# A change to a kernel

A Trainium2 kernel in Tile for eight cores. Each change is traced through the code before it is run; then its result is given, and at the end why.

## The inputs

From the reference program:

~~~python
D_MODEL = 1024
BATCH = 1
SEQ = 512
DEPTH = 4
N_MIXERS = 3
N_ATTN_LAYERS = (DEPTH + 2) // 3
N_CONV_LAYERS = (DEPTH + 1) // 3
N_POOL_LAYERS = DEPTH // 3
N_HEADS = 8
HEAD_DIM = D_MODEL // N_HEADS // 2
ROT_DIM = HEAD_DIM // 4
ROPE_THETA = 500000.0
Q_BLOCK = 128
LAMBDA_STD = 0.1
CONV_WIDTH = 31
POOL_WINDOWS = (2, 4, 8, 16)
N_POOL_GROUPS = len(POOL_WINDOWS)
POOL_GROUP = D_MODEL // N_POOL_GROUPS
D_FF = int(math.ceil(8 * D_MODEL / 3 / 256) * 256)
ALPHA = float((2 * DEPTH) ** 0.25)
BETA = float((8 * DEPTH) ** -0.25)
LN_EPS = 1e-5
kernel_name = 'hybrid_diffattn_conformer_pool_deepnorm'
_drawn_inputs = setup_float32
def setup_float32(seed: int = 0) -> dict:
    key = jax.random.key(0)
    ks = jax.random.split(key, 24)
    D = D_MODEL
    f32 = jnp.float32
    nrm = lambda k, shape, s: jax.random.normal(k, shape, f32) * s
    return {
        'x': nrm(ks[0], (BATCH, SEQ, D), 1.0),
        'attn_wqkv': nrm(ks[1], (N_ATTN_LAYERS, D, 3 * D), D ** -0.5),
        'attn_wo': nrm(ks[2], (N_ATTN_LAYERS, D, D), BETA * D ** -0.5),
        'attn_lambda': nrm(ks[3], (N_ATTN_LAYERS, 4, HEAD_DIM), LAMBDA_STD),
        'attn_subln_g': 1.0 + nrm(ks[4], (N_ATTN_LAYERS, 2 * HEAD_DIM), 0.02),
        'conv_pw1_w': nrm(ks[5], (N_CONV_LAYERS, D, 2 * D), D ** -0.5),
        'conv_pw1_b': nrm(ks[6], (N_CONV_LAYERS, 2 * D), 0.02),
        'conv_dw_w': nrm(ks[7], (N_CONV_LAYERS, CONV_WIDTH, D), CONV_WIDTH ** -0.5),
        'conv_dw_b': nrm(ks[8], (N_CONV_LAYERS, D), 0.02),
        'conv_ln_g': 1.0 + nrm(ks[9], (N_CONV_LAYERS, D), 0.02),
        'conv_ln_b': nrm(ks[10], (N_CONV_LAYERS, D), 0.02),
        'conv_pw2_w': nrm(ks[11], (N_CONV_LAYERS, D, D), BETA * D ** -0.5),
        'conv_pw2_b': nrm(ks[12], (N_CONV_LAYERS, D), 0.02),
        'pool_w': nrm(ks[13], (N_POOL_LAYERS, N_POOL_GROUPS, POOL_GROUP, POOL_GROUP), BETA * POOL_GROUP ** -0.5),
        'pool_b': nrm(ks[14], (N_POOL_LAYERS, D), 0.02),
        'pool_scale': 1.0 + nrm(ks[15], (N_POOL_LAYERS, D), 0.1),
        'ffn_w13': nrm(ks[16], (DEPTH, D, 2 * D_FF), D ** -0.5),
        'ffn_w2': nrm(ks[17], (DEPTH, D_FF, D), BETA * D_FF ** -0.5),
        'ln1_g': 1.0 + nrm(ks[18], (DEPTH, D), 0.02),
        'ln1_b': nrm(ks[19], (DEPTH, D), 0.02),
        'ln2_g': 1.0 + nrm(ks[20], (DEPTH, D), 0.02),
        'ln2_b': nrm(ks[21], (DEPTH, D), 0.02),
    }
def setup_float32(seed=0):
    import zlib
    import numpy as np
    out = dict(_drawn_inputs(seed))
    spreads = {}
    factors = {'attn_lambda': 5.94,
     'attn_subln_g': 22.256,
     'conv_pw1_b': 8.0,
     'conv_dw_b': 8.0,
     'conv_ln_g': 24.937,
     'conv_ln_b': 23.495,
     'conv_pw2_b': 4.548,
     'pool_b': 4.57,
     'pool_scale': 3.584}
    for name, (base, spread) in spreads.items():
        noise = np.random.default_rng([zlib.crc32(name.encode()), seed]).standard_normal(out[name].shape)
        drawn = base * np.exp(spread * noise) if base else spread * noise
        out[name] = __import__('jax').numpy.asarray(drawn.astype(out[name].dtype))
    for name, factor in factors.items():
        out[name] = (out[name] * factor).astype(out[name].dtype)
    return out
def setup_inputs():
    return {k: jnp.asarray(v).astype(jnp.bfloat16) for k, v in setup_float32(0).items()}
~~~

## The kernel

This version passes the check below. Parts that the changes do not touch are left out, as marked.

~~~python
import math
import numpy as np
import ml_dtypes
import concourse.bass as bass
from concourse import mybir
G8 = [list(range(8))]
BF = mybir.dt.bfloat16
F32 = mybir.dt.float32
ALU = mybir.AluOpType
ACTF = mybir.ActivationFunctionType
AX = mybir.AxisListType
ET = mybir.EngineType
D = 1024
S = 512
HC = 352
DEPTH = 4
NT = 4
ALPHA = float((2 * DEPTH) ** 0.25)
EPS = 1e-5
R8 = ("core_a", "core_b", "hbm")
R4 = ("core_a", "core_b")
MT = [(0, 128), (128, 128), (256, 96)]
SEM = 0.15
WQ = (5.5, 7.0, 8.4)
ACT_LOAD = 1.28
LATE = {}
PEC = 1.0 / 1950.0
# ... lines 28 to 40 left out
def _tables():
# ... lines 42 to 47 left out
    blk = ((qq[:, None] % 16 == qq[None, :] % 16) / 1024.0).astype(np.float32)
# ... lines 49 to 54 left out
        for to in range(128):
# ... lines 56 to 65 left out
    cf = np.concatenate([ident, blk, rope.reshape(128, NT * 32)], 1).astype(np.float32)
    return dict(cb=cb, cf=cf, pm=pm.astype(bf))
class Plan:
    def __init__(self, banks, late):
# ... lines 70 to 72 left out
        self.stage = {}
        self.late = late
        self.table = None
        self.last = 0.0
    def add(self, gen):
        g = [gen, None]
        self._next(g, None)
        self.gens.append(g)
    def _next(self, g, val):
        try:
            g[1] = g[0].send(val)
        except StopIteration:
            g[1] = None
    def release(self, kind, i, t):
# ... lines 87 to 93 stand in the diff
                    continue
                opts, ready, prio, bank, emit = it
                if callable(ready):
                    ready = ready()
                    if ready == math.inf:
                        continue
                bi, bt = None, 0.0
                if bank:
                    fr = self.banks[bank]
                    bi = min(range(len(fr)), key=lambda i: fr[i])
# ... lines 104 to 110 stand in the diff
                    if e == "A" and self.table is None:
                        dur += ACT_LOAD
                    elif tab and tab != self.table:
                        dur += ACT_LOAD
# ... lines 115 to 127 stand in the diff
            if e == "A":
                self.table = tab or self.table or "exp"
            if bank:
                self.banks[bank][bi] = math.inf
            res = None
            if not dry:
                res = emit(e, bi) if bank else emit(e)
            self._next(g, (end + (0.05 if e == "PE" else 0.0), bi, res))
def kernel(tc, ins, outs):
# ... lines 137 to 140 left out
    V, A, PE, POOL = nc.vector, nc.scalar, nc.tensor, nc.gpsimd
    NB = 7
    plan = Plan({"F": NB, "H": 1}, LATE)
    def cp(e, o, i):
        if e == "V":
            V.tensor_copy(o, i)
        elif e == "A":
            A.copy(o, i)
        else:
            POOL.tensor_copy(o, i)
# ... lines 151 to 153 left out
    ):
        bankF = [pp_.tile([128, 512], F32, name=f"bk{i}") for i in range(NB)]
        bankH = [pp_.tile([128, 1024], BF, name="bkh")]
        tiles = {}
        def T(name, shape, dtype):
            if name not in tiles:
                tiles[name] = wp.tile(shape, dtype, name=name)
            return tiles[name]
# ... lines 162 to 164 left out
        identf, blk = cf[:, 0:128], cf[:, 128:256]
# ... lines 166 to 170 left out
        wo = [T(f"wo{j}", [128, 1024], BF) for j in range(2)]
        w13 = [T(f"w13_{l}", [128, 8, 2, HC], BF) for l in range(4)]
        w2 = [T(f"w2_{l}", [128, 3, 1024], BF) for l in range(4)]
# ... lines 174 to 176 left out
        rows = T("rows", [38, 128], BF)
# ... lines 178 to 180 left out
        pls = T("pls", [128, 128], BF)
        pm = T("pm", [128, 3, 128], BF)
        XT = [T(f"XT{t}", [128, 8, 128], BF) for t in range(NT)]
        RB = [T(f"RB{t}", [128, 8, 128], BF) for t in range(NT)]
        PR = [T(f"PR{t}", [128, 128], BF) for t in range(NT)]
        FIN = [XT[t][:].rearrange("f q p -> f (q p)") for t in range(NT)]
        STR = [T(f"STR{t}", [128, 8, 2], F32) for t in range(NT)]
        kT = [T(f"kT{j}", [128, 512], BF) for j in range(2)]
        vS = [T(f"vS{j}", [128, NT, 128], BF) for j in range(2)]
# ... lines 190 to 198 stand in the diff
        last_pe = [None]
        def mm(o, lhsT, rhs, start, stop, **kw):
            last_pe[0] = PE.matmul(o, lhsT, rhs, start=start, stop=stop, **kw)
        def tr(o, i, idn=None):
            last_pe[0] = PE.transpose(o, i, ident if idn is None else idn)
        SY, SC = nc.sync, nc.scalar
        SC.dma_start(out=cb[:], in_=tabs["cb"][:])
        SY.dma_start(out=xin[0][:], in_=ins["x"][0, 0:128, :])
        wqsrc = [ins["attn_wqkv"][j].rearrange("(t p) (s h c) -> p t s h c", p=128, s=3, h=8) for j in range(2)]
# ... lines 208 to 218 left out
        PD.dma_start(out=rows[36:38], in_=ins["attn_subln_g"][:])
        PD.dma_start(out=rows[0:31], in_=ins["conv_dw_w"][0])
        PD.dma_start(out=rows[31:32], in_=ins["conv_dw_b"][:])
# ... lines 222 to 224 left out
        for i, nm in enumerate(("ln1_g", "ln1_b", "ln2_g", "ln2_b")):
# ... lines 226 to 261 left out
        def weights():
            at = 11.0
            for dur, gap, fn in pieces():
                def emit(e, fn=fn):
# ... lines 266 to 275 left out
        nlam = T("nlam", [128, 2], F32)
        sg = T("sg", [128, 2], F32)
# ... lines 278 to 280 left out
        dwb, cg, cbeta, b1a = (rowsT[:, c:c + 1] for c in (31, 32, 33, 34))
        avail = {}
        def need(r, *names):
            return lambda: max([r] + [avail.get(n, math.inf) for n in names])
        def setup():
# ... lines 286 to 289 left out
            def e1(e):
                for j in range(2):
                    V.tensor_tensor(out=lprod[:, j], in0=lv[:, j, :, 0, :], in1=lv[:, j, :, 1, :], op=ALU.mult)
                V.tensor_reduce(out=lsum[:], in_=lprod[:], axis=AX.X, op=ALU.add)
                A.activation(lexp[:], lsum[:], ACTF.Exp)
                for j, i in ((0, 0), (1, 3)):
                    li = 0.8 - 0.6 * math.exp(-0.3 * i)
                    V.tensor_scalar(out=nlam[:, j:j + 1], in0=lexp[:, j, 1:2], scalar1=lexp[:, j, 0:1], scalar2=-li, op0=ALU.subtract, op1=ALU.add)
            end, _, _ = yield ([("V", 1.5)], 11.5, 0, None, e1)
            avail["nlam"] = end + SEM
            def e2(e, b):
                tr(bankH[0][:, 0:38], rows[:], ident[0:38, 0:38])
            end, b, _ = yield ([("PE", 0.14)], 10.0, 0, "H", e2)
            def e3(e):
                V.tensor_copy(rowsT[:], bankH[0][:, 0:38])
                V.tensor_scalar(out=hbg[:], in0=rowsT[:, 35:36], scalar1=0.5, scalar2=None, op0=ALU.mult)
                for j, i in ((0, 0), (1, 3)):
                    li = 0.8 - 0.6 * math.exp(-0.3 * i)
                    V.tensor_scalar(out=sg[:, j:j + 1], in0=rowsT[:, 36 + j:37 + j], scalar1=1.0 - li, scalar2=None, op0=ALU.mult)
# ... lines 309 to 316 left out
        def diags():
            for k in range(31):
                def e7(e, k=k):
# ... lines 320 to 324 left out
        def norms():
            for i in (0, 1, 4, 2, 3):
                n = 512 if i < 4 else 128
                rdy = (16.0, 34.0, 70.0, 105.0, 36.0)[i]
                def e4(e, bi, i=i, n=n):
                    mm(bankF[bi][:, 0:n], spread, lnr[:, 4 * i:4 * i + n // 128].rearrange("q l f -> q (l f)"), True, True)
                end, b, _ = yield ([("PE", n * PEC)], rdy, 3, "F", e4)
                def e5(e, b=b, i=i, n=n):
# ... lines 333 to 338 left out
        with tc.collective(replica_groups=G8, shared_outs=[t[:] for t in allb], sems=68) as cx:
            sems = list(cx.sems)
            def xfer(dst, src, ready, dma, **kw):
                def e1(e):
                    s = sems.pop(0)
                    inc = cx.remote_dma_broadcast_einops(dst, src, remote_sem=s, **kw)
                    cx.wait_inc(s, inc, acquire=[dst])
                end, _, _ = yield ([("P", 0.08)], ready + SEM, 0, None, e1)
                end, _, _ = yield ([("DMA", dma)], end + 0.4, 0, None, lambda e: None)
                return end + 0.4
            def to_xt(src, t, ready):
                def e1(e, b):
                    tr(bankH[b][:, 0:128], src)
                end, b, _ = yield ([("PE", 0.07)], ready + SEM, 0, "H", e1)
                sx = T(f"sx{t}", [128, 128], BF)
                def e2(e):
                    cp(e, sx[:], bankH[b][:, 0:128])
                end, _, _ = yield ([("V", 0.13), ("A", 0.16)], end + SEM, 0, None, e2)
                plan.release("H", b, end)
                return (yield from xfer(XT[t][:], sx[:].rearrange("f (q p) -> f q p", q=8), end, 0.73,
                                        repeat="R f q p -> S f q (R p)"))
            def first_xt(t):
                rdy = (3.2, 9.8, 11.0, 11.8)[t]
                def e1(e, b):
                    for k in range(8):
                        tr(bankH[b][:, k * 128:(k + 1) * 128], xin[t][:, k * 128:(k + 1) * 128])
                end, b, _ = yield ([("PE", 8 * 0.07)], rdy, 0, "H", e1)
                def e2(e):
                    V.tensor_copy(XT[t][:, 0:4].rearrange("f q p -> f (q p)"), bankH[b][:, 0:512])
                def e3(e):
                    A.copy(XT[t][:, 4:8].rearrange("f q p -> f (q p)"), bankH[b][:, 512:1024])
                end, _, _ = yield ([("V", 0.33)], end + SEM, 0, None, e2)
# ... lines 371 to 377 stand in the diff
                bs = []
                for hf in range(2):
                    def e1(e, b, hf=hf):
                        for m in range(nk):
                            mm(bankF[b][:], lhs(m), w_of(m)[:, hf * 512:(hf + 1) * 512], m == 0, m == nk - 1)
                    end, b, _ = yield ([("PE", nk * 512 * PEC)], ready + SEM, 1, "F", e1)
                    bs.append((end, b))
# ... lines 385 to 392 stand in the diff
            def add_up(t, ready):
                rb = RB[t]
                t1 = T(f"t1_{t}", [128, 4, 128], BF)
                t2 = T(f"t2_{t}", [128, 2, 128], BF)
                def e1(e):
                    V.tensor_tensor(out=t1[:], in0=rb[:, 0:4], in1=rb[:, 4:8], op=ALU.add)
                end, _, _ = yield ([("V", 0.34)], ready, 0, None, e1)
                def e2(e):
                    V.tensor_tensor(out=t2[:], in0=t1[:, 0:2], in1=t1[:, 2:4], op=ALU.add)
                end, _, _ = yield ([("V", 0.2)], end + 0.06, 0, None, e2)
                return end, [t2[:, 0], t2[:, 1]]
            def layer_norm(t, l, ready, terms, G, B, extra=None):
                lns = [f"ln{l}"]
                st = T(f"st{t}", [128, 2], F32)
                z = T(f"z{t}", [128, 128], F32)
                cur, sc = xb[t], ALPHA
                seq = ([extra] if extra is not None else []) + terms
                for i, tm in enumerate(seq):
                    last = i == len(seq) - 1
                    o = z if last else T(f"z{i}_{t}", [128, 128], F32)
                    def e1(e, o=o, cur=cur, sc=sc, tm=tm, last=last):
                        V.scalar_tensor_tensor(out=o[:], in0=cur, scalar=sc, in1=tm, op0=ALU.mult, op1=ALU.add,
                                               accum_out=st[:, 0:1] if last else None)
                    end, _, _ = yield ([("V", 0.2)], need(ready + 0.06, *(["ln4"] if tm is extra else [])), 0, None, e1)
                    ready = end
                    cur, sc = o[:], 1.0
                def e2(e):
                    sq = T(f"sq{t}", [128, 128], BF)
# ... lines 421 to 438 stand in the diff
                def e7(e):
                    V.scalar_tensor_tensor(out=y[:], in0=z[:], scalar=bankF[b][:, 0:1], in1=G, op0=ALU.subtract, op1=ALU.mult)
                end7, _, _ = yield ([("V", 0.27)], need(end5, *lns), 0, None, e7)
                plan.release("F", b, end7)
                def e8(e):
                    V.scalar_tensor_tensor(out=xb[t], in0=y[:], scalar=rs[:], in1=B, op0=ALU.mult, op1=ALU.add)
                end, _, _ = yield ([("V", 0.27)], max(end6, end7) + SEM, 0, None, e8)
                return end
# ... lines 447 to 476 stand in the diff
                for sidx in range(3):
                    def e1(e, b=None, sidx=sidx):
                        if sidx == 0:
                            qkb[0] = b
                        for k in range(8):
                            mm(bankF[qkb[0]][:, sidx * 128:(sidx + 1) * 128], XT[t][:, k, :], wqkv[j][:, k, sidx, :], k == 0, k == 7)
                    end, b, _ = yield ([("PE", 1024 * PEC)], max(ready, WQ[sidx] if j == 0 else 0.0), 1, "F" if sidx == 0 else None, e1)
                    if sidx == 0:
# ... lines 485 to 490 left out
                def e2(e):
                    A.copy(qk[:, :, 16:64], pv[:, :, 16:64])
                    A.copy(vS[j][:, t, :], bankF[b][:, 256:384])
                enda, _, _ = yield ([("A", 0.37)], end + SEM, 0, None, e2)
                def e3(e):
                    V.tensor_tensor(out=m1[:], in0=pv[:, :, 0:16], in1=rope[:, t, 0:16].unsqueeze(1).to_broadcast([128, 4, 16]), op=ALU.mult)
                    V.tensor_tensor(out=mr[:, :, 0:8], in0=pv[:, :, 8:16], in1=rope[:, t, 16:24].unsqueeze(1).to_broadcast([128, 4, 8]), op=ALU.mult)
                    V.tensor_tensor(out=mr[:, :, 8:16], in0=pv[:, :, 0:8], in1=rope[:, t, 24:32].unsqueeze(1).to_broadcast([128, 4, 8]), op=ALU.mult)
                    V.tensor_tensor(out=qk[:, :, 0:16], in0=m1[:], in1=mr[:], op=ALU.add)
                endv, _, _ = yield ([("V", 0.6)], end + SEM, 0, None, e3)
                plan.release("F", b, max(enda, endv))
                def e4(e, b):
                    qf = qk[:].rearrange("p g d -> p (g d)")
                    tr(bankH[b][:, 0:128], qf[:, 0:128])
                    tr(bankH[b][:, 128:256], qf[:, 128:256])
# ... lines 506 to 517 stand in the diff
                for m in range(2):
                    r = slice(64 * m, 64 * m + 64)
                    def e6(e, b, m=m, r=r):
                        mm(bankF[b][:, t * 128:nk], ident, maskb, True, False, skip_group_check=True)
                        mm(bankF[b][:, t * 128:nk], qT[r], kT[j][r, t * 128:nk], False, True, skip_group_check=True)
                        if t:
                            mm(bankF[b][:, 0:t * 128], qT[r], kT[j][r, 0:t * 128], True, True, skip_group_check=True)
                    end, b, _ = yield ([("PE", (nk + 128) * PEC)], end + SEM if m == 0 else end, 0, "F", e6)
                    sb.append((end, b))
                ends = []
# ... lines 528 to 549 stand in the diff
                        mm(o, pp[:, 0, kb * 128:(kb + 1) * 128], ident, True, False)
                        mm(o, pp[:, 1, kb * 128:(kb + 1) * 128], dg[:], False, True)
                end, b, _ = yield ([("PE", 2 * nk * PEC)], end + SEM, 0, "F", e10)
                aT = T(f"aT{t % 2}", [128, 4, 128], BF)
                def e11(e):
                    cp(e, aT[:, 0:t + 1].rearrange("p a b -> p (a b)"), bankF[b][:, 0:nk])
                end, _, _ = yield ([("V", 0.1 + nk / 960), ("A", 0.1 + nk / 1200)], end + SEM, 0, None, e11)
# ... lines 557 to 617 stand in the diff
                    def e5(e, b=None, ks=ks):
                        if b is not None:
# ... lines 620 to 627 stand in the diff
                    A.activation(c2[:, 1], bankF[b][:, 0:128], ACTF.Square, bias=dwb)
# ... lines 629 to 636 stand in the diff
                    cp(e, st[:], bankF[b][:, 0:2])
                end, _, _ = yield ([("V", 0.13), ("A", 0.1)], end + SEM, 0, None, e8)
# ... lines 639 to 674 stand in the diff
                end, _, _ = yield ([("A", 0.39, "silu")], end + SEM, 0, None, e14)
                return (yield from project(t, end, lambda m: ac[:], lambda m: pw2, 1))
            xw_done = {}
            def pool(t, ready):
                xs = T(f"xs{t}", [128, 2, 128], BF)
                xw = T(f"xw{t}", [128, 128], BF)
                def e1(e):
                    V.tensor_copy(xs[:], XT[t][:, bass.ds((pid // 2) * 2, 2), :])
                end, _, _ = yield ([("V", 0.25)], ready, 0, None, e1)
                def e2(e, b):
                    for h in range(2):
                        mm(bankF[b][:, 0:128], xs[:, h], plw[:, h], h == 0, h == 1)
                end, b, _ = yield ([("PE", 0.14)], end + SEM, 0, "F", e2)
                def e3(e):
                    cp(e, xw[:], bankF[b][:, 0:128])
                end, _, _ = yield ([("V", 0.2), ("A", 0.18)], end + SEM, 0, None, e3)
                plan.release("F", b, end)
                xw_done[t] = end
                def e4(e, b):
                    mm(bankF[b][:, 0:128], pm[:, 1 if t else 0], xw[:], True, t == 0)
                    if t:
                        mm(bankF[b][:, 0:128], pm[:, 2], tiles[f"xw{t - 1}"][:], False, True)
                end, b, _ = yield ([("PE", 0.14)], max(end, xw_done.get(t - 1, 0.0)) + SEM, 0, "F", e4)
                y = T(f"y_{t}", [128, 128], F32)
                yo = T(f"yo{t}", [128, 128], BF)
                def e5(e):
# ... lines 701 to 706 left out
            def chunk(t):
                end = yield from first_xt(t)
                for l in range(4):
# ... lines 710 to 729 left out
                    else:
                        end = yield from xfer(FIN[t], xb[t], end, 0.73, repeat="R (q p) f -> S (R p) (q f)", sizes={"q": 8, "p": 16})
                        def e1(e):
                            SY.dma_start(out=out[0, t * 128:(t + 1) * 128, :], in_=FIN[t])
# ... lines 734 to 742 left out
~~~

## The check

Each version is built for the chip and then run in the instruction-level simulator with its race detector on. The run must end, and the outputs must be finite and agree with the reference within bounds. A version can fail by a data race, a semaphore race, a deadlock, NaN or inf, wrong values, a read of memory that it has not written, or a refusal by the build. The simulator fills memory that was never written with NaN and refuses most reads of bytes that still belong to an earlier tile. Tile gives a tile its slot at its first write; tiles of one tag take their slots in the order in which the code first writes them, while other ready work may be reordered; a deadlock over slots is found when the kernel is built.

## Change 1, to the kernel above

~~~diff
--- before.py
+++ after.py
@@ -87,7 +87,7 @@
         self.banks[kind][i] = t + SEM
     def run(self, dry=False):
         while True:
-            best = None
+            cand = []
             for n, g in enumerate(self.gens):
                 it = g[1]
                 if it is None:
@@ -104,7 +104,7 @@
                     bt = fr[bi]
                     if bt == math.inf:
                         continue
-                off = self.late.get((n, self.stage.get(n, 0)), 0.0)
+                best = None
                 for opt in opts:
                     e, dur = opt[0], opt[1]
                     tab = opt[2] if len(opt) > 2 else None
@@ -115,13 +115,18 @@
                     st = max(self.free.get(e, 0.0), ready, bt)
                     if e == "PE" and st < 16.0:
                         dur *= 1.6
-                    key = (st + off + (0 if len(opts) == 1 else dur * 0.5), prio, ready, n)
-                    if best is None or key < best[0]:
-                        best = (key, g, e, st, dur, bank, bi, emit, tab)
-            if best is None:
+                    c = (st + (0 if len(opts) == 1 else dur * 0.5), st, e, dur, tab)
+                    if best is None or c < best:
+                        best = c
+                late = self.late.get((n, self.stage.get(n, 0)), 0.0)
+                cand.append((best, (prio + late, ready, n), g, bank, bi, emit))
+            if not cand:
                 assert all(g[1] is None for g in self.gens), "plan is stuck"
                 return
-            _, g, e, st, dur, bank, bi, emit, tab = best
+            first = min(cand, key=lambda c: (c[0][1], c[1]))
+            lim = first[0][1] + self.late.get("window", 0.0)
+            same = [c for c in cand if c[0][2] == first[0][2] and c[0][1] <= lim]
+            (_, st, e, dur, tab), (_, _, n), g, bank, bi, emit = min(same, key=lambda c: c[1])
             end = st + dur
             self.free[e] = end
             self.last = max(self.last, end)
@@ -190,9 +195,15 @@
         hcv = T("hcv", [128, 30 + 512], BF)
         diag = T("diag", [128, 31, 128], BF)
         ones_b = T("ones_b", [128, 1], BF)
+        epsr = T("epsr", [1, 4], F32)
+        avg_b = T("avg_b", [128, 1], BF)
         ones_f = T("ones_f", [128, 128], F32)
         mhalf = T("mhalf", [128, 1], F32)
         V.memset(ones_b[:], 1.0)
+        V.memset(epsr[:], 0.0)
+        V.memset(epsr[:, 1:2], EPS)
+        V.memset(epsr[:, 3:4], EPS / 8)
+        V.memset(avg_b[:], 1.0 / D)
         V.memset(ones_f[:], 1.0)
         V.memset(mhalf[:], -0.5)
         V.memset(hcv[:, 0:30], 0.0)
@@ -371,7 +382,7 @@
                 end2, _, _ = yield ([("A", 0.48)], end - 0.33, 0, None, e3)
                 plan.release("H", b, max(end, end2))
                 return max(end, end2)
-            def project(t, ready, lhs, w_of, nk):
+            def project(t, ready, lhs, w_of, nk, scale=None, sready=0.0):
                 sb = T(f"sb{t}", [128, 8, 128], BF)
                 sbf = sb[:].rearrange("p q f -> p (q f)")
                 done = []
@@ -385,8 +396,13 @@
                 for hf in range(2):
                     end, b = bs[hf]
                     def e2(e, b=b, hf=hf):
-                        cp(e, sbf[:, hf * 512:(hf + 1) * 512], bankF[b][:])
-                    end, _, _ = yield ([("V", 0.6), ("A", 0.5)], end + SEM, 0, None, e2)
+                        if scale is None:
+                            cp(e, sbf[:, hf * 512:(hf + 1) * 512], bankF[b][:])
+                        elif e == "V":
+                            V.tensor_scalar(out=sbf[:, hf * 512:(hf + 1) * 512], in0=bankF[b][:], scalar1=scale, scalar2=None, op0=ALU.mult)
+                        else:
+                            A.mul(sbf[:, hf * 512:(hf + 1) * 512], bankF[b][:], scale)
+                    end, _, _ = yield ([("V", 0.6), ("A", 0.48)], max(end, sready) + SEM, 0, None, e2)
                     plan.release("F", b, end)
                     done.append(end)
                 return (yield from xfer(RB[t][:], sb[:], max(done), 0.73, rearrange="R (S p) q f -> S (q p) R f"))
@@ -421,18 +437,16 @@
                     A.activation(sq[:], z[:], ACTF.Square, accum_out=st[:, 1:2])
                 end, _, _ = yield ([("A", 0.29)], ready + SEM, 0, None, e2)
                 def e3(e, b):
-                    mm(bankF[b][:, 0:2], blk, st[:], True, True)
+                    mm(bankF[b][:, 0:2], ones_f[0:1, :], epsr[:, 0:2], True, False)
+                    mm(bankF[b][:, 0:2], blk, st[:], False, True)
                 end, b, _ = yield ([("PE", 0.1)], end + SEM, 0, "F", e3)
-                m2 = T(f"m2_{t}", [128, 1], F32)
                 v = T(f"v_{t}", [128, 1], F32)
                 rs = T(f"rs_{t}", [128, 1], F32)
                 y = T(f"y_{t}", [128, 128], F32)
-                def e4(e):
-                    A.activation(m2[:], bankF[b][:, 0:1], ACTF.Square)
-                end4, _, _ = yield ([("A", 0.06)], end + SEM, 0, None, e4)
                 def e5(e):
-                    V.tensor_scalar(out=v[:], in0=bankF[b][:, 1:2], scalar1=m2[:], scalar2=EPS, op0=ALU.subtract, op1=ALU.add)
-                end5, _, _ = yield ([("V", 0.13)], end4 + SEM, 0, None, e5)
+                    V.scalar_tensor_tensor(out=v[:], in0=bankF[b][:, 0:1], scalar=bankF[b][:, 0:1], in1=bankF[b][:, 1:2],
+                                           op0=ALU.mult, op1=ALU.subtract, reverse1=True)
+                end5, _, _ = yield ([("V", 0.13)], end + SEM, 0, None, e5)
                 def e6(e):
                     POOL.tensor_tensor(out=rs[:], in0=v[:], in1=mhalf[:], op=ALU.pow)
                 end6, _, _ = yield ([("P", 0.5)], end5 + SEM, 0, None, e6)
@@ -447,30 +461,62 @@
             def ffn(t, l, ready):
                 hid = T(f"hid{t}", [128, 3, 128], BF)
                 sl = T(f"sl{t}", [128, 3, 128], BF)
-                b2 = []
-                for s in range(2):
-                    for mi, (c0, cn) in enumerate(MT):
-                        def e1(e, b=None, s=s, mi=mi, c0=c0, cn=cn):
-                            bk = bankF[b if mi == 0 else b2[s]]
-                            for k in range(8):
-                                mm(bk[0:cn, mi * 128:(mi + 1) * 128], w13[l][:, k, s, c0:c0 + cn], XT[t][:, k, :], k == 0, k == 7)
-                        end, b, _ = yield ([("PE", 1024 * PEC)], ready, 1, "F" if mi == 0 else None, e1)
+                sb = T(f"sb{t}", [128, 8, 128], BF)
+                sbf = sb[:].rearrange("p q f -> p (q f)")
+                bk = [None, None]
+                pk = [None, None]
+                def up(s, mi):
+                    c0, cn = MT[mi]
+                    def e1(e, b=None):
                         if mi == 0:
-                            b2.append(b)
-                    if s == 0:
-                        endg = end
-                bg, bu = b2
-                def e2(e):
-                    A.activation(sl[:, 0:2], bankF[bg][:, 0:256].rearrange("p (m c) -> p m c", m=2), ACTF.Silu)
-                    A.activation(sl[0:96, 2], bankF[bg][0:96, 256:384], ACTF.Silu)
-                ends, _, _ = yield ([("A", 0.42, "silu")], endg + SEM, 0, None, e2)
-                plan.release("F", bg, ends)
-                def e3(e):
-                    V.tensor_tensor(out=hid[:, 0:2], in0=sl[:, 0:2], in1=bankF[bu][:, 0:256].rearrange("p (m c) -> p m c", m=2), op=ALU.mult)
-                    V.tensor_tensor(out=hid[0:96, 2], in0=sl[0:96, 2], in1=bankF[bu][0:96, 256:384], op=ALU.mult)
-                endh, _, _ = yield ([("V", 0.54)], max(end, ends) + SEM, 0, None, e3)
-                plan.release("F", bu, endh)
-                return (yield from project(t, endh, lambda m: hid[0:MT[m][1], m], lambda m: w2[l][0:MT[m][1], m], 3))
+                            bk[s] = b
+                        for k in range(8):
+                            mm(bankF[bk[s]][0:cn, mi * 128:(mi + 1) * 128], w13[l][:, k, s, c0:c0 + cn], XT[t][:, k, :], k == 0, k == 7)
+                    end, b, _ = yield ([("PE", 1024 * PEC)], ready, 1, "F" if mi == 0 else None, e1)
+                    if mi == 0:
+                        pk[s] = b
+                    return end
+                def act(mi, end):
+                    cn = MT[mi][1]
+                    def e2(e):
+                        A.activation(sl[0:cn, mi], bankF[bk[0]][0:cn, mi * 128:(mi + 1) * 128], ACTF.Silu)
+                    end, _, _ = yield ([("A", 0.16, "silu")], end + SEM, 0, None, e2)
+                    return end
+                def mul(mi, end):
+                    cn = MT[mi][1]
+                    def e3(e):
+                        V.tensor_tensor(out=hid[0:cn, mi], in0=sl[0:cn, mi], in1=bankF[bk[1]][0:cn, mi * 128:(mi + 1) * 128], op=ALU.mult)
+                    end, _, _ = yield ([("V", 0.2)], end + SEM, 0, None, e3)
+                    return end
+                def down(hf, ms, end):
+                    def e1(e):
+                        for m in ms:
+                            cn = MT[m][1]
+                            mm(bankF[bk[hf]][:], hid[0:cn, m], w2[l][0:cn, m, hf * 512:(hf + 1) * 512], m == 0, m == 2)
+                    end, _, _ = yield ([("PE", len(ms) * 512 * PEC)], end + SEM, 1, None, e1)
+                    return end
+                def out_(hf, end):
+                    def e2(e):
+                        cp(e, sbf[:, hf * 512:(hf + 1) * 512], bankF[bk[hf]][:])
+                    end, _, _ = yield ([("V", 0.6), ("A", 0.48)], end + SEM, 0, None, e2)
+                    plan.release("F", pk[hf], end)
+                    return end
+                hd = []
+                g = yield from up(0, 0)
+                for mi in range(3):
+                    u = yield from up(1, mi)
+                    a = yield from act(mi, g)
+                    if mi < 2:
+                        g = yield from up(0, mi + 1)
+                        hd.append((yield from mul(mi, max(a, u))))
+                d = yield from down(0, (0,), max(hd[0], a))
+                hd.append((yield from mul(2, max(a, u))))
+                d = yield from down(0, (1,), hd[1])
+                d = yield from down(0, (2,), hd[2])
+                d1 = yield from down(1, (0, 1, 2), hd[2])
+                o0 = yield from out_(0, d)
+                o1 = yield from out_(1, d1)
+                return (yield from xfer(RB[t][:], sb[:], max(o0, o1), 0.73, rearrange="R (S p) q f -> S (q p) R f"))
             def attention(t, j, ready):
                 nk = (t + 1) * 128
                 qkb = [None]
@@ -506,12 +552,14 @@
                 end, b, _ = yield ([("PE", 0.14)], max(enda, endv) + SEM, 0, "H", e4)
                 qT = T(f"qT{t}", [128, 128], BF)
                 def e5(e):
-                    cp(e, qT[:], bankH[b][:, 0:128])
+                    if e == "V":
+                        V.tensor_scalar(out=qT[:], in0=bankH[b][:, 0:128], scalar1=0.125, scalar2=None, op0=ALU.mult)
+                    else:
+                        A.mul(qT[:], bankH[b][:, 0:128], 0.125)
                     cp(e, kT[j][:, t * 128:nk], bankH[b][:, 128:256])
                 end, _, _ = yield ([("V", 0.26), ("A", 0.32)], end + SEM, 0, None, e5)
                 plan.release("H", b, end)
                 pp = T(f"pp{t % 2}", [128, 2, 512], BF)
-                mx = T(f"mx{t}", [128, 2], F32)
                 nm = T(f"nm{t}", [128, 2], F32)
                 sm = T(f"sm{t}", [128, 2], F32)
                 sb = []
@@ -528,22 +576,24 @@
                 for m in range(2):
                     end, b = sb[m]
                     def e7(e, b=b, m=m):
-                        V.reduce_max(mx[:, m:m + 1], bankF[b][:, 0:nk], axis=AX.X)
-                        V.tensor_scalar(out=nm[:, m:m + 1], in0=mx[:, m:m + 1], scalar1=-0.125, scalar2=None, op0=ALU.mult)
-                    end, _, _ = yield ([("V", 0.13 + 0.13 + nk / 960)], end + SEM, 0, None, e7)
+                        V.reduce_max(nm[:, m:m + 1], bankF[b][:, 0:nk], axis=AX.X, negate=True)
+                    end, _, _ = yield ([("V", 0.07 + nk / 960)], end + SEM, 0, None, e7)
                     def e8(e, b=b, m=m):
-                        A.activation(pp[:, m, 0:nk], bankF[b][:, 0:nk], ACTF.Exp, bias=nm[:, m:m + 1], scale=0.125, accum_out=sm[:, m:m + 1])
+                        A.activation(pp[:, m, 0:nk], bankF[b][:, 0:nk], ACTF.Exp, bias=nm[:, m:m + 1], scale=1.0, accum_out=sm[:, m:m + 1])
                     end, _, _ = yield ([("A", 0.24 + nk / 1200, "exp")], end + SEM, 0, None, e8)
                     plan.release("F", b, end)
                     ends.append(end)
-                rc = T(f"rc{t}", [128, 2], F32)
+                rc = T(f"rc{t}", [128, 1], F32)
                 c1 = T(f"c1_{t}", [128, 1], F32)
+                es = T(f"es{t}", [128, 1], F32)
                 dg = T(f"dg{t}", [128, 128], BF)
                 def e9(e):
-                    V.reciprocal(rc[:], sm[:])
-                    V.scalar_tensor_tensor(out=c1[:], in0=sm[:, 0:1], scalar=rc[:, 1:2], in1=nlam[:, j:j + 1], op0=ALU.mult, op1=ALU.mult)
+                    V.reciprocal(rc[:], sm[:, 1:2])
+                    V.scalar_tensor_tensor(out=c1[:], in0=sm[:, 0:1], scalar=rc[:], in1=nlam[:, j:j + 1], op0=ALU.mult, op1=ALU.mult)
                     V.tensor_scalar(out=dg[:], in0=ident, scalar1=c1[:], scalar2=None, op0=ALU.mult)
-                end, _, _ = yield ([("V", 0.6)], need(max(ends) + SEM, "nlam"), 0, None, e9)
+                    V.tensor_scalar(out=es[:], in0=sm[:, 0:1], scalar1=sm[:, 0:1], scalar2=EPS, op0=ALU.mult, op1=ALU.mult)
+                end, _, _ = yield ([("V", 0.66)], need(max(ends) + SEM, "nlam"), 0, None, e9)
+                end -= 0.1
                 def e10(e, b):
                     for kb in range(t + 1):
                         o = bankF[b][:, kb * 128:(kb + 1) * 128]
@@ -557,61 +607,54 @@
                 plan.release("F", b, end)
                 def e12(e, b):
                     for kb in range(t + 1):
-                        mm(bankF[b][:, 0:128], aT[:, kb], vS[j][:, kb, :], kb == 0, kb == t)
+                        mm(bankF[b][:, 0:128], vS[j][:, kb, :], aT[:, kb], kb == 0, kb == t)
                 end, b, _ = yield ([("PE", nk * PEC)], end + SEM, 0, "F", e12)
-                ssq = T(f"ssq{t}", [128, 1], F32)
                 v = T(f"v_{t}", [128, 1], F32)
                 rs = T(f"rs_{t}", [128, 1], F32)
-                on = T(f"on{t}", [128, 128], BF)
+                oT = T(f"oT{t}", [128, 128], BF)
+                sq = T(f"sq{t}", [128, 128], BF)
+                def e18(e):
+                    V.tensor_scalar(out=oT[:], in0=bankF[b][:, 0:128], scalar1=sg[:, j:j + 1], scalar2=None, op0=ALU.mult)
+                endo, _, _ = yield ([("V", 0.26)], need(end + SEM, "rows"), 0, None, e18)
                 def e13(e):
-                    sq = T(f"sq{t}", [128, 128], BF)
-                    A.activation(sq[:], bankF[b][:, 0:128], ACTF.Square, scale=rc[:, 0:1], accum_out=ssq[:])
-                end, _, _ = yield ([("A", 0.34)], end + SEM, 0, None, e13)
-                def e14(e):
-                    V.tensor_scalar(out=v[:], in0=ssq[:], scalar1=1.0 / 128, scalar2=EPS, op0=ALU.mult, op1=ALU.add)
-                end, _, _ = yield ([("V", 0.1)], end + SEM, 0, None, e14)
+                    A.activation(sq[:], bankF[b][:, 0:128], ACTF.Square)
+                ends_, _, _ = yield ([("A", 0.16)], end + SEM, 0, None, e13)
+                plan.release("F", b, max(ends_, endo))
+                def e14(e, b):
+                    mm(bankF[b][:, 0:1], sq[:], ones_b[:], True, True)
+                end, b, _ = yield ([("PE", 0.06)], ends_ + SEM, 0, "F", e14)
                 def e15(e):
+                    V.tensor_scalar(out=v[:], in0=bankF[b][:, 0:1], scalar1=1.0 / 128, scalar2=es[:], op0=ALU.mult, op1=ALU.add)
+                end, _, _ = yield ([("V", 0.13)], end + SEM, 0, None, e15)
+                plan.release("F", b, end)
+                def e16(e):
                     POOL.tensor_tensor(out=rs[:], in0=v[:], in1=mhalf[:], op=ALU.pow)
-                end, _, _ = yield ([("P", 0.5)], end + SEM, 0, None, e15)
-                def e16(e):
-                    V.tensor_scalar(out=on[:], in0=bankF[b][:, 0:128], scalar1=rc[:, 0:1], scalar2=rs[:], op0=ALU.mult, op1=ALU.mult)
-                end, _, _ = yield ([("V", 0.32)], end + SEM, 0, None, e16)
-                plan.release("F", b, end)
-                def e17(e, b):
-                    tr(bankH[b][:, 0:128], on[:])
-                end, b, _ = yield ([("PE", 0.07)], end + SEM, 0, "H", e17)
-                oT = T(f"oT{t}", [128, 128], BF)
-                def e18(e):
-                    if e == "V":
-                        V.tensor_scalar(out=oT[:], in0=bankH[b][:, 0:128], scalar1=sg[:, j:j + 1], scalar2=None, op0=ALU.mult)
-                    else:
-                        A.mul(oT[:], bankH[b][:, 0:128], sg[:, j:j + 1])
-                end, _, _ = yield ([("V", 0.19), ("A", 0.25)], need(end + SEM, "rows"), 0, None, e18)
-                plan.release("H", b, end)
-                return (yield from project(t, end, lambda m: oT[:], lambda m: wo[j], 1))
+                end, _, _ = yield ([("P", 0.5)], end + SEM, 0, None, e16)
+                return (yield from project(t, endo, lambda m: oT[:], lambda m: wo[j], 1, scale=rs[:], sready=end))
             def conv(t, ready):
                 bb = [None]
-                for s in range(2):
+                for s in (1, 0):
                     def e1(e, b=None, s=s):
-                        if s == 0:
+                        if s:
                             bb[0] = b
                         for k in range(8):
                             mm(bankF[bb[0]][:, s * 128:(s + 1) * 128], pw1[:, k, s, :], XT[t][:, k, :], k == 0, k == 7)
-                    end, _, _ = yield ([("PE", 1024 * PEC)], ready, 1, "F" if s == 0 else None, e1)
-                b = bb[0]
+                    end, b_, _ = yield ([("PE", 1024 * PEC)], ready, 1, "F" if s else None, e1)
+                    if s:
+                        b, endg = b_, end
                 th = T(f"th{t}", [128, 128], F32)
-                a1 = T(f"a1_{t}", [128, 128], F32)
+                t1 = T(f"th1_{t}", [128, 128], F32)
                 def e2(e):
                     A.activation(th[:], bankF[b][:, 128:256], ACTF.Tanh, bias=hbg[:], scale=0.5)
-                enda, _, _ = yield ([("A", 0.2)], need(end + SEM, "rows"), 0, None, e2)
+                enda, _, _ = yield ([("A", 0.25)], need(endg + SEM, "rows"), 0, None, e2)
                 def e3(e):
-                    V.tensor_scalar(out=a1[:], in0=bankF[b][:, 0:128], scalar1=b1a, scalar2=None, op0=ALU.add)
-                endv, _, _ = yield ([("V", 0.25)], end + SEM, 0, None, e3)
-                plan.release("F", b, max(enda, endv))
+                    POOL.tensor_scalar(out=t1[:], in0=th[:], scalar1=1.0, scalar2=None, op0=ALU.add)
+                endv, _, _ = yield ([("P", 0.4)], enda + SEM, 0, None, e3)
                 o0 = 30 + t * 128
                 def e4(e):
-                    V.scalar_tensor_tensor(out=hcv[:, o0:o0 + 128], in0=th[:], scalar=1.0, in1=a1[:], op0=ALU.add, op1=ALU.mult)
-                end, _, _ = yield ([("V", 0.2)], max(enda, endv) + SEM, 0, None, e4)
+                    V.scalar_tensor_tensor(out=hcv[:, o0:o0 + 128], in0=bankF[b][:, 0:128], scalar=b1a, in1=t1[:], op0=ALU.add, op1=ALU.mult)
+                end, _, _ = yield ([("V", 0.26)], max(end, endv) + SEM, 0, None, e4)
+                plan.release("F", b, end)
                 r0 = need(end + SEM, "diag")
                 for c in range(4):
                     ks = range(c * 8, min(31, c * 8 + 8))
@@ -620,8 +663,9 @@
                             bb[0] = b
                         for k in ks:
                             mm(bankF[bb[0]][:, 0:128], diag[:, k], hcv[:, t * 128 + k:t * 128 + k + 128], k == 0, k == 30)
-                    end, _, _ = yield ([("PE", len(ks) * 128 * PEC)], r0, 1, "F" if c == 0 else None, e5)
-                b = bb[0]
+                    end, b_, _ = yield ([("PE", len(ks) * 128 * PEC)], r0, 1, "F" if c == 0 else None, e5)
+                    if c == 0:
+                        b = b_
                 c2 = T(f"c2_{t}", [128, 2, 128], BF)
                 def e6(e):
                     A.activation(c2[:, 0], bankF[b][:, 0:128], ACTF.Identity, bias=dwb)
@@ -629,8 +673,9 @@
                 end, _, _ = yield ([("A", 0.5)], end + SEM, 0, None, e6)
                 plan.release("F", b, end)
                 def e7(e, b):
+                    mm(bankF[b][:, 0:2], ones_f[0:1, :], epsr[:, 2:4], True, False, skip_group_check=True)
                     for s in range(2):
-                        mm(bankF[b][:, s:s + 1], c2[:, s], ones_b[:], True, True)
+                        mm(bankF[b][:, s:s + 1], c2[:, s], avg_b[:], False, True, skip_group_check=True)
                 end, b, _ = yield ([("PE", 0.08)], end + SEM, 0, "F", e7)
                 st = T(f"cst{t}", [128, 2], F32)
                 def e8(e):
@@ -639,36 +684,38 @@
                 plan.release("F", b, end)
                 end = yield from xfer(STR[t][:], st[:], end, 0.05, repeat="R p f -> S p R f")
                 tot = T(f"tot{t}", [128, 2], F32)
-                mu = T(f"mu{t}", [128, 1], F32)
-                m2 = T(f"m2_{t}", [128, 1], F32)
                 v = T(f"v_{t}", [128, 1], F32)
                 rs = T(f"rs_{t}", [128, 1], F32)
-                nmr = T(f"nmr{t}", [128, 1], F32)
                 dd = T(f"dd{t}", [128, 2, 128], F32)
+                cd = T(f"cd{t}", [128, 128], F32)
+                ac = T(f"ac{t}", [128, 128], BF)
+                y = T(f"y_{t}", [128, 128], F32)
                 def e9(e):
                     V.tensor_reduce(out=tot[:], in_=STR[t][:].rearrange("p r f -> p f r"), axis=AX.X, op=ALU.add)
-                    V.tensor_scalar(out=mu[:], in0=tot[:, 0:1], scalar1=1.0 / D, scalar2=None, op0=ALU.mult)
-                    V.scalar_tensor_tensor(out=m2[:], in0=mu[:], scalar=mu[:], in1=mu[:], op0=ALU.mult, op1=ALU.bypass) if False else V.tensor_tensor(out=m2[:], in0=mu[:], in1=mu[:], op=ALU.mult)
-                    V.scalar_tensor_tensor(out=v[:], in0=tot[:, 1:2], scalar=1.0 / D, in1=m2[:], op0=ALU.mult, op1=ALU.subtract)
-                    V.tensor_scalar(out=v[:], in0=v[:], scalar1=EPS, scalar2=None, op0=ALU.add)
-                end, _, _ = yield ([("V", 0.87)], end, 0, None, e9)
+                    V.scalar_tensor_tensor(out=v[:], in0=tot[:, 0:1], scalar=tot[:, 0:1], in1=tot[:, 1:2],
+                                           op0=ALU.mult, op1=ALU.subtract, reverse1=True)
+                end, _, _ = yield ([("V", 0.28)], end, 0, None, e9)
+                def e9b(e):
+                    V.tensor_scalar(out=dd[:, 0], in0=identf, scalar1=tot[:, 0:1], scalar2=None, op0=ALU.mult)
+                endm, _, _ = yield ([("V", 0.2)], end, 0, None, e9b)
                 def e10(e):
                     POOL.tensor_tensor(out=rs[:], in0=v[:], in1=mhalf[:], op=ALU.pow)
-                end, _, _ = yield ([("P", 0.5)], end + SEM, 0, None, e10)
+                endp, _, _ = yield ([("P", 0.5)], end + SEM, 0, None, e10)
+                def e12(e, b):
+                    mm(bankF[b][:, 0:128], ones_f[:], dd[:, 0], True, True)
+                end, b, _ = yield ([("PE", 512 * PEC)], endm + SEM, 0, "F", e12)
+                def e13(e):
+                    V.tensor_tensor(out=cd[:], in0=c2[:, 0], in1=bankF[b][:, 0:128], op=ALU.subtract)
+                endc, _, _ = yield ([("V", 0.2)], end + SEM, 0, None, e13)
                 def e11(e):
-                    V.scalar_tensor_tensor(out=nmr[:], in0=mu[:], scalar=-1.0, in1=rs[:], op0=ALU.mult, op1=ALU.mult)
-                    V.tensor_scalar(out=dd[:, 0], in0=identf, scalar1=rs[:], scalar2=None, op0=ALU.mult)
-                    V.tensor_scalar(out=dd[:, 1], in0=identf, scalar1=nmr[:], scalar2=None, op0=ALU.mult)
-                end, _, _ = yield ([("V", 0.46)], end + SEM, 0, None, e11)
-                def e12(e, b):
-                    mm(bankF[b][:, 0:256], ones_f[:], dd[:].rearrange("p a b -> p (a b)"), True, True)
-                end, b, _ = yield ([("PE", 1024 * PEC)], end + SEM, 0, "F", e12)
-                y = T(f"y_{t}", [128, 128], F32)
-                ac = T(f"ac{t}", [128, 128], BF)
-                def e13(e):
-                    V.tensor_tensor(out=y[:], in0=c2[:, 0], in1=bankF[b][:, 0:128], op=ALU.mult)
-                    V.tensor_tensor(out=y[:], in0=y[:], in1=bankF[b][:, 128:256], op=ALU.add)
-                end, _, _ = yield ([("V", 0.5)], end + SEM, 0, None, e13)
+                    V.tensor_scalar(out=dd[:, 1], in0=identf, scalar1=rs[:], scalar2=None, op0=ALU.mult)
+                end, _, _ = yield ([("V", 0.2)], endp + SEM, 0, None, e11)
+                def e12b(e):
+                    mm(bankF[b][:, 128:256], ones_f[:], dd[:, 1], True, True)
+                end, _, _ = yield ([("PE", 512 * PEC)], end + SEM, 0, None, e12b)
+                def e13b(e):
+                    V.tensor_tensor(out=y[:], in0=cd[:], in1=bankF[b][:, 128:256], op=ALU.mult)
+                end, _, _ = yield ([("V", 0.2)], max(end, endc) + SEM, 0, None, e13b)
                 plan.release("F", b, end)
                 def e14(e):
                     A.activation(ac[:], y[:], ACTF.Silu, bias=cbeta, scale=cg)
~~~

### Trace

1. Hunks in the diff's order.
- `Plan.run`: collects candidates, takes the earliest start, and breaks ties by priority.
- Constants: `epsr` [1,4] F32, `avg_b` [128,1] BF.
- `project`: optional per-row `scale` and `sready`.
- `layer_norm`: EPS enters through a K=1 matmul. `m2` goes. `e5` becomes one `scalar_tensor_tensor`.
- `ffn`: split per `mi`. The down product reuses the two "F" banks.
- `attention`: 0.125 moves into `qT`, and the max is negated in the reduction. `rc` shrinks to [128,1] and `es` is new. The output is computed transposed, and normalisation moves to `project`.
- `conv`: gate first, `t1` on Pool, bank indices held in `b_`.
- conv statistics: `avg_b` and `epsr[:, 2:4]`. The mean and the inverse deviation are spread by two matmuls into one bank.

2. Planner. Can a comparison or an empty choice break it? The options of one step name different engines, so `(…, st, e, dur, tab)` is decided before `tab` could compare None with a string. `first` is itself in `same`, because `lim >= first[0][1]` when `LATE = {}`. `n` is unpacked before the lines that follow. Nothing breaks here.

3. Can the banks run out? `ffn` holds one bank, asks for a second, and keeps both to `out_`. With four chunks each holding one, three of the seven remain. Three chunks then get their second, which uses all seven banks, and the fourth waits for a release that those three can reach. The lasting holders in the other layers also need at most two. No bank cycle appears in the printed lines.

4. Constants. `epsr` is set to 0 whole, then column 1 to EPS and column 3 to EPS/8. `epsr[:, 0:2]` is [0, EPS] and `epsr[:, 2:4]` is [0, EPS/8]. `avg_b` is 1/1024, a power of two and exact in bf16. The memsets stand before every read.

5. `layer_norm`, `e3`. `ones_f[0:1, :]` is [1,128] and `epsr[:, 0:2]` is [1,2], so the result is [128,2]. The first matmul has start and writes [0, EPS]. The second adds `blk` times `st` with start False. The bank then holds mean in column 0 and E[z²]+EPS in column 1, which is the intended value.

6. `layer_norm`, `e5`: `in0=bankF[b][:, 0:1], scalar=bankF[b][:, 0:1], in1=bankF[b][:, 1:2]`. The intended value is in1 − mean², that is variance plus EPS. Are the operands legal? `in0` is a tensor input in PSUM, and `in1` is a second tensor input in PSUM. The Trainium skill's page on PSUM says that a VectorE instruction may take at most one tensor input from PSUM, and that with two the chip reads the second as zeros and reports nothing. Pointer scalars do not count, so `scalar` is not the issue. `in0` and `in1` are.

7. Does any line copy column 1 to SBUF first? `bankF` comes from `pp_.tile([128, 512], F32 …)`, and `e3` writes exactly this bank. Between `e3` and `e5` there is no copy, since the removed `e4` was the only step in between. The old form had one PSUM tensor, `in0=bankF[b][:, 1:2]`, with `m2` in SBUF as scalar. The operand rule is therefore broken in every `layer_norm`, on every schedule. Had the zeros been read, `v` would be −mean², and `pow` with −0.5 on Pool would give NaN for a nonzero mean.

8. `ffn`, remaining checks. `up(0,0), up(1,0), act(0), up(0,1), mul(0), up(1,1), act(1), up(0,2), mul(1), up(1,2), act(2)` come first, and only then `down(0,(0,))`. That first down matmul has start and overwrites bank `bk[0]`, whose last reader `act(2)` is already in program order. `down(1,…)` comes after `mul(2)`, the last reader of `bk[1]`. Down uses K = 128, 128, 96, with start at m=0 and stop at m=2. Only bits are cleared by each `up` group's start, so finished columns keep their data. `mul` has `sl` in SBUF and one bank in PSUM, which is legal.

9. `attention`. `qT` times 0.125 is exact in bf16. The additive mask is no longer divided by eight, which only strengthens a negative mask; its value stands in a left-out line. `negate=True` gives −max for the bias.
   - With `vS` as lhsT and `aT` as rhs, the product is [feature, query], so `sg` per partition is per feature.
   - `sq` against `ones_b` gives one sum per query.
   - `v = ssq/128 + EPS·sm0²` is the old denominator multiplied by sm0², so `rs` replaces `rc` times the old factor.
   - `project` puts queries on partitions, and `scale=rs[:]` is [128,1]. The algebra holds.

10. `conv`. `e4` is (x + b1a)·(tanh + 1), the same product as before, with `t1` in SBUF and one PSUM input. Pool's new `e3` touches only SBUF. `b` is rebound at c == 0 only after `e4` was emitted.
    - Statistics: EPS/8 from each of eight cores sums to EPS. In `e9`, `tot` is in SBUF for all inputs, so the same fused form is legal there.
    - `e13` and `e13b` each have one PSUM operand. `e12b` starts in columns 128:256 and leaves the data of 0:128, and `e13` against `e12b` is a same-bank pair that Tile orders.

11. Does the new order let chunk t read `kT` or `hcv` before chunk t−1 wrote them? The printed generators carry no gate for it, and the chunk body's lines 710 to 729 are left out. Among equal starts the earlier ready time wins, and chunks begin at 3.2, 9.8, 11.0 and 11.8, so order tends to hold. This stays a possible fault, not a shown one.

12. Weighing. The certain finding is `e5` of `layer_norm`, with two PSUM tensor inputs on one VectorE instruction. It needs no particular schedule, and it is an operand fault visible when the instruction is built. The Trainium skill does not say whether the builder tests it. If it does not, NaN follows under the zero-read behaviour, or a correct value if the simulator ignores the rule. A refusal by the build is met before either, so that is the forecast, with real uncertainty.

Verdict before the run: the build refuses it (chance of passing: 34 in 100).

### Result

The version was refused by the build.

~~~text
ValueError: I-664: both tensor inputs of this Vector instruction are in PSUM, and the engine takes the second as zeros. Copy one of them to SBUF first
I-664 was traced at kernel.py:519
~~~

## Trying a fix

Steps 6 and 7 found it: `e5` of `layer_norm` passes `bankF[b][:, 0:1]` as `in0` and `bankF[b][:, 1:2]` as `in1`, the pair of I-664. Line 519 matches no printed numbering. Copying column 0 to SBUF suffices; no other printed Vector instruction pairs two PSUM tensors.

~~~diff
--- before.py
+++ after.py
@@ -444,8 +444,10 @@
                 rs = T(f"rs_{t}", [128, 1], F32)
                 y = T(f"y_{t}", [128, 128], F32)
+                mc = T(f"mc{t}", [128, 1], F32)
                 def e5(e):
-                    V.scalar_tensor_tensor(out=v[:], in0=bankF[b][:, 0:1], scalar=bankF[b][:, 0:1], in1=bankF[b][:, 1:2],
+                    V.tensor_copy(mc[:], bankF[b][:, 0:1])
+                    V.scalar_tensor_tensor(out=v[:], in0=mc[:], scalar=mc[:], in1=bankF[b][:, 1:2],
                                            op0=ALU.mult, op1=ALU.subtract, reverse1=True)
-                end5, _, _ = yield ([("V", 0.13)], end + SEM, 0, None, e5)
+                end5, _, _ = yield ([("V", 0.26)], end + SEM, 0, None, e5)
                 def e6(e):
                     POOL.tensor_tensor(out=rs[:], in0=v[:], in1=mhalf[:], op=ALU.pow)
~~~

With `mc` in SBUF, `in1` is the only PSUM tensor of the instruction, and `v` is still E[z²]+EPS minus mean². Four [128, 1] tiles are added, where the removed `m2_` tiles stood before. The bank is released only after `e7`. The planned duration shifts the schedule a little. What remains is a fault the refusal hid: chunk order over `kT` and `hcv`, or the left-out mask. These weigh less than the fix. Chance of passing: 77 in 100.

The patched version passed the check.

The run confirms that one copy of column 0 to SBUF removes the refusal and that the values hold; the patched version was not run on a chip. The patch cures the fault for the check, keeps the fused step, and adds one Vector copy in each `layer_norm`, where the change had dropped the Scalar step `e4`. The forecast's mask fault was a guess at left-out lines.

## Why change 1 failed

The Trainium skill's page on PSUM decides the case: at most one tensor input of a VectorE instruction may come from PSUM, and pointer scalars do not count. Before the change, `e4` put the squared mean in `m2` in SBUF, so `e5` had one PSUM tensor input. Conv's `e9` has the same fused form and is legal, because `tot` is in SBUF.

On a chip. The build refuses this version, so no program exists and nothing reaches a chip.

The trace in hindsight. The forecast was right. Step 6 decided it, and step 7 closed the escape by finding no copy between `e3` and `e5`. Step 11 states the tie rule incompletely: the key `(prio + late, ready, n)` compares the priority first, so the earlier ready time wins only between steps of equal priority. The message settles the doubt in step 12: the build does test this rule. Steps 9 and 11 touched left-out lines, the mask's value and the chunk body. The patched version keeps the same `kT` and `hcv` code and passed the check, so the possible order fault in step 11 did not appear there.

To carry over. When a change fuses Vector steps and drops an intermediate SBUF tile, list the memory of each tensor input of the new instruction; only one may be in PSUM, pointer scalars aside.
